# A change to a kernel

A Trainium2 kernel in raw Bass. Each change is traced through the code before it is run; then its result is given, and at the end why.

## The inputs

From the reference program:

~~~python
D_MODEL = 1024
BATCH = 1
SEQ = 256
DEPTH = 2
CHUNK = 64
N_META = 16
N_PAD = CHUNK - N_META
N_MIXERS = 2
RMS_EPS = 1e-6
L2_EPS = 1e-6
GDN_QK_HEADS = 8
GDN_V_HEADS = 16
GDN_HEAD_DIM = 128
GDN_CONV = 4
GDN_KEY_DIM = GDN_QK_HEADS * GDN_HEAD_DIM
GDN_VAL_DIM = GDN_V_HEADS * GDN_HEAD_DIM
GDN_QKV_DIM = 2 * GDN_KEY_DIM + GDN_VAL_DIM
GDN_IN = GDN_QKV_DIM + GDN_VAL_DIM + 2 * GDN_V_HEADS
ML_HEADS = 4
ML_QK_DIM = 128
ML_V_DIM = 256
ML_GATE_CAP = 15.0
ML_QK_TOT = ML_HEADS * ML_QK_DIM
ML_V_TOT = ML_HEADS * ML_V_DIM
ML_IN = 2 * ML_QK_TOT + 2 * ML_V_TOT + 2 * ML_HEADS
FFN_DIM = 2816
FFN_CONV = 3
N_GDN_LAYERS = (DEPTH + 1) // 2
N_ML_LAYERS = DEPTH // 2
MEM_LEN = 256
POOL_GROUPS = 4
POOL_WINDOWS = (2, 4, 8, 16)
POOL_WIDTH = D_MODEL // 2
POOL_GC = POOL_WIDTH // POOL_GROUPS
N_HEADS = 8
HEAD_DIM = 64
ATTN_WIDTH = N_HEADS * HEAD_DIM
IDX_HEADS = 8
IDX_DIM = 64
TOPK_MAX = 256
Q_BLOCK = 128
ATTN_SCALE = HEAD_DIM ** -0.5
MEM_HEADS = 4
MEM_HEAD_DIM = 128
def setup_inputs(seed=0):
    out = dict(first_inputs(seed))
    for name, value in second_inputs(seed + 1).items():
        if name != "x":
            out[name + "_2"] = value
    return out
def setup_inputs(seed=0):
    import zlib
    import numpy as np
    out = dict(_drawn_inputs(seed))
    spreads = {}
    factors = {'ffn_conv_b': 3.852,
     'norm_g_2': 7.088,
     'pool_scale_2': 8.0,
     'mem_norm_g_2': 8.0,
     'rel_bias_2': 2.898}
    for name, (base, spread) in spreads.items():
        noise = np.random.default_rng([zlib.crc32(name.encode()), seed]).standard_normal(out[name].shape)
        drawn = base * np.exp(spread * noise) if base else spread * noise
        out[name] = __import__('jax').numpy.asarray(drawn.astype(out[name].dtype))
    for name, factor in factors.items():
        out[name] = (out[name] * factor).astype(out[name].dtype)
    return out
~~~

## The kernel

This version passes the check below. Parts that the changes do not touch are left out, as marked.

~~~python
from contextlib import ExitStack
import numpy as np
import concourse.bass as bass
from concourse import mybir
F32 = mybir.dt.float32
F32R = mybir.dt.float32r
ALU = mybir.AluOpType
ACT = mybir.ActivationFunctionType
AX = mybir.AxisListType.X
D = 1024
KD = 8
T = 272
N = 256
# ... lines 14 to 81 left out
    def inc(self, *events, by=1):
        name = SEM.get(events[0][0], events[0][0])
        self.count[name] = self.count.get(name, 0) + by
        for e in events:
            self.value[e] = (name, self.count[name])
        return (events if self.dry else self.sem(name)), by
# ... lines 88 to 90 left out
    def wait_ge(self, *event):
        if self.dry:
            self.eng.due.append(event)
            return
        name, v = self.events.value[event]
        if self.seen.get(name, 0) < v:
            self.seen[name] = v
            self.eng.wait_ge(self.events.sem(name), v)
class Clock:
    def __init__(self, fixed, each, when):
        self.at, self.done, self.fixed, self.each, self.when = 0.0, 0.0, fixed, each, when
# ... lines 102 to 108 left out
    def then_inc(self, events, by):
        self.open[-1][3].extend(events)
# ... lines 111 to 139 left out
    def dma_start(self, out, in_):
        return self.spend(0.1 if not self.each else 0.6, 2.0 + 128 * size(out) * 4 / 380e3)
# ... lines 142 to 185 left out
def weave(flow, programs, clocks, start):
# ... lines 187 to 196 left out
    def spawn(*names):
        live.extend([n, pe.at] for n in names)
# ... lines 199 to 244 left out
def build(nc, arr):
    plan = []
    with ExitStack() as ctx:
        ev = Events(ctx, nc)
        inc = ev.inc
# ... lines 250 to 262 left out
        sq = sb("sq", [128, KD, T])
# ... lines 264 to 267 left out
        ARENA = 25152
        base = nc.sbuf_base
        arena = sb("arena", [128, ARENA])
        arenaR = nc.alloc_sbuf_tensor_at("arenaR", [128, ARENA], F32R, offset=base)
# ... lines 272 to 278 stand in the diff
            n = 1
            for s in shape:
                n *= s
            o = top[0] if at is None else at
            v = (arenaR if r else arena)[:, o:o + n]
            if at is None:
                top[0] += n
# ... lines 286 to 294 left out
        def V(name, i, p=128, n=1):
            o = VOFF[name] + i
            return vec[0:p, o:o + n]
# ... lines 298 to 308 left out
        def lmask(s, P):
            return bcm(C("lm", 16 * LV.index(s) + 16 * (s > 1), min(P, 32))[0:P], 4)
# ... lines 311 to 328 left out
        top[0] = 0
# ... lines 330 to 334 left out
        mark = top[0]
# ... lines 336 to 338 left out
        top[0] = mark
# ... lines 340 to 346 left out
        sqf = sq[:, :, :].rearrange("p a b -> p (a b)")
# ... lines 348 to 363 left out
        top[0] = 0
        fH, fL, ct = al(NF, T, r=True), al(NF, T, r=True), [al(T) for _ in range(6)]
        ftop = top[0]
        rrep = al(8, 511)
# ... lines 368 to 376 stand in the diff
        top[0] = 0
        mq = al(4, T)
# ... lines 379 to 398 left out
        top[0] = 0
# ... lines 400 to 428 left out
        gH, gL = al(KD, N, r=True, at=YB), al(KD, N, r=True, at=YB + 8 * N)
        mHs.append(al(KD, N, r=True, at=m2))
        mLs.append(al(KD, N, r=True, at=m1))
# ... lines 432 to 456 left out
        def tensor(pe, run, dry):
            w = Gate(pe, ev, dry)
            done = set()
# ... lines 460 to 464 left out
            def spawn(*names):
                if dry:
                    dry[-1](*names)
# ... lines 468 to 470 left out
            def until(*name):
                while dry and name not in done:
                    yield WAIT
# ... lines 474 to 973 left out
            def gdn():
# ... lines 975 to 980 left out
                for ph, tiles in enumerate(GDN_TILES):
                    if ph == 3:
                        yield from until("vuse", 0, 2)
                    def freed(m):
                        kind, x = tiles[m]
# ... lines 986 to 1118 left out
            def mlstm():
# ... lines 1120 to 1130 left out
                spawn(("mls",))
                d = dense("mli", ("ml_w_in", 0), cols[8:], KD, both(aH, aL), T, need, freed, m0=8)
                for m in range(8, 24):
                    for k in range(KD):
                        next(d)
                        if k == KD - 1:
                            if m in (11, 15):
                                done.add(("mv", (m - 8) // 4))
                            if m >= 16:
                                done.add(("og", m - 16))
# ... lines 1141 to 1143 left out
                yield from until("mls")
# ... lines 1145 to 1147 left out
                yield from mix_sums("ml", ("ml_w_out", 0), KD, both(hH[:, :, LATE:T], hL[:, :, LATE:T], N + 2), N + 2, need2)
            def mem():
# ... lines 1150 to 1155 left out
                for k in range(KD):
                    b = bg.get("mtr", k)
                    w.wait_ge("memx", 1)
                    for x in range(2):
                        t = tr(psum[b][:, x * 128:(x + 1) * 128], memx[:, x, k * 128:(k + 1) * 128])
                    t.then_inc(*inc(("mtr", k)))
                    yield 4.0
                    bg.put(b, ("memN", k))
# ... lines 1164 to 1169 stand in the diff
                    for h in range(8):
                        yield from room(bg, 1)
                        b = bg.get("ix", l, x, h)
# ... lines 1173 to 1181 left out
                    done.add(("madd", l, x))
            def heads(l, x, pi):
# ... lines 1184 to 1211 left out
            def mheads(l, x, pi):
# ... lines 1213 to 1238 left out
            def att(l, x):
# ... lines 1240 to 1244 left out
                spawn(("heads", l, x, 0), ("heads", l, x, 1))
                yield 0.1
                for pi in range(2):
                    yield from until("heads", l, x, pi)
# ... lines 1249 to 1257 left out
                done.add(("att", l, x))
            def matt(l, x):
                yield from until("att", l, 1)
                if x:
                    yield from until("matt", l, 0)
                yield from room(bg, 2)
                b = bg.get("mbo", l, x)
                spawn(("mheads", l, x, 0), ("mheads", l, x, 1))
                yield 0.1
                for pi in range(2):
                    yield from until("mheads", l, x, pi)
# ... lines 1269 to 1272 left out
                w.wait_ge("myt", l, x)
                for m in range(4):
                    t = tr(psum[b][:, m * 128:(m + 1) * 128], ytok[:, m * 128:(m + 1) * 128])
# ... lines 1276 to 1293 stand in the diff
                    return dense(name + str(l), key, [c0 + 128 * m for m in range(4)], KD, rhs, N, need, freed)
                def two(a):
                    freed = lambda m: [("mk" + ("a" if m % 2 else "d"), l, m)]
                    return dense(f"mk{l}", ("w_mem_kv_2", l), [128 * m for m in (a, a + 1)], KD, both(mHs[l], mLs[l], N), N,
# ... lines 1298 to 1305 left out
                yield from tokens(f"mv{l}", ("w_mem_kv_2", l), 512, mHs[l], mLs[l], mneed,
# ... lines 1307 to 1323 left out
                spawn(("index", l))
# ... lines 1325 to 1343 left out
                spawn(("matt", l, 0), ("matt", l, 1))
                yield from until("madd", l, 1)
                for br in range(3):
                    if br:
                        for x in range(2):
                            yield from until("att" if br == 1 else "matt", l, x)
                    for m in range(KD):
                        yield from dense(f"g{l}{br}", ("w_in_2", l), [4680 + br * D + 128 * m], KD, rhs, N, need,
# ... lines 1352 to 1358 left out
                                    w.wait_ge(f"y{br}", l, 1)
                        yield from dense(f"b{l}{br}", ("w_branch_2", l, br), [128 * m], 4, both(yH[br], yL[br], N), N, yneed,
                                         lambda m: [("bm", l, br, m)], m0=m)
# ... lines 1362 to 1369 stand in the diff
                    for k in range(KD):
                        next(d)
                        if k == KD - 1 and l == 0:
                            if m in (2, 4, 6):
                                stat("x0", m - 2, ("sqm", "x0", m - 2), N, buf=mixT, start=m == 2)
                            if m == 7:
                                stat("x0", 6, ("sqa", "x0", 6), N, buf=mixT)
# ... lines 1377 to 1384 stand in the diff
                    for k in range(KD):
                        w.wait_ge("sqp" if k % 4 == 3 else "sqa", "x1", k)
                        t = mm(psum[b][:, 0:1], mixT[:, k, x * 128:(x + 1) * 128], ones[:, 0:1], k == 0, k == KD - 1)
                    t.then_inc(*inc(("sum", x)))
                for k2 in range(2):
                    for x in range(2):
# ... lines 1391 to 1397 left out
                        for k in range(4):
                            w.wait_ge("xs", 4 * k2 + k)
                            t = tr(psum[b][:, k * 128:(k + 1) * 128], sq[:, 4 * k2 + k, x * 128:(x + 1) * 128])
                        t.then_inc(*inc(("fin", x, k2)))
            def main():
# ... lines 1403 to 1428 left out
                spawn(("rel",))
                add_norm("gdn", "f0n", T)
                yield from ffn("f0", 0, "f0n", T, 0)
                yield from until("rel")
                add_norm("f0", "mln", T)
                yield from mlstm()
                spawn(("mem",))
                add_norm("ml", "f1n", N + 2)
                yield from ffn("f1", 1, "f1n", N + 2, 2)
                yield from until("mem")
# ... lines 1439 to 1442 left out
                yield from second(0)
                yield from second(1)
# ... lines 1445 to 1451 stand in the diff
            def split(q):
                u, raw, hi, _ = splits(q)
# ... lines 1454 to 1456 left out
                act.activation(hi, raw, ACT.Copy, bias=0.0, scale=1.0).then_inc(*inc(("hi", q)))
            feed = Feed(split)
            def a(out, in_, f, bias=0.0, scale=1.0, accum=None):
                return act.activation(out, in_, f, bias=bias, scale=scale, accum_out=accum)
            def dummy():
# ... lines 1462 to 1464 left out
                a(dum[:, 0:1], V("one", 0), ACT.Sqrt).then_inc(*inc(("dum", dums[0])))
            def root(i, n, before):
# ... lines 1467 to 1469 left out
                a(ssr[:, 0:n], psum[0][:, 0:n], ACT.Sqrt, bias=V("eps", 0), scale=1.0 / D).then_inc(*inc(("ssq", i)))
            def scale(i, k, hs, g, n):
                w.wait_ge("php" if k >= 6 else "ph", i, k // 2)
                a(mixT[:, k, 0:n], hs[:, k, :], ACT.Copy, scale=V("norm_w" if i != "xn0" else "ng2", g + k)).then_inc(*inc(("sca", i, k)))
            def highs(i, n, x=mixT):
                for j in range(4):
                    s = slice(2 * j, 2 * j + 2)
                    w.wait_ge("nm", i, j)
                    a(aH[:, s, 0:n], x[:, s, 0:n], ACT.Copy).then_inc(*inc(("nhi", i, j)))
            def squares(i, hs, n, g):
                for j in range(4):
                    w.wait_ge("ph" if j < 3 else "php", i, j)
                    a(sq[:, 2 * j:2 * j + 2, 0:n], hs[:, 2 * j:2 * j + 2, :], ACT.Square).then_inc(*inc(("sqa", i, j)))
                scale(i, 0, hs, g, n)
                scale(i, 1, hs, g, n)
            def add_norm(mix, i, n):
                w.wait_ge("nS1", mix)
                a(tok("s1", n), psum[0][:, 0:GROUPS[n]], ACT.Sqrt, bias=V("eps", 0), scale=1.0 / D).then_inc(*inc(("ts1", mix)))
                w.wait_ge("tu", mix)
                a(tok("s2", n), tok(ENERGY[mix][1], n), ACT.Sqrt, bias=V("eps", 0), scale=1.0 / D).then_inc(*inc(("ts2", i)))
# ... lines 1490 to 1495 left out
            def mix_sums(name, K, n, gi):
                dummy()
                for m in range(KD):
                    for k in range(K):
                        feed.take(128)
                        if k == K - 1:
                            b = ps(name, m)[:, 0:n]
                            w.wait_ge("tile", name, m)
                            a(sq[:, m, 0:n], b, ACT.Square).then_inc(*inc(("nsq", name, m)))
                            a(mixT[:, m, 0:n], b, ACT.Copy, scale=V("norm_w", gi + m)).then_inc(*inc(("nmx", name, m)))
                            a(sc[:, m, 0:n], b, ACT.Square, scale=V("norm_w", gi + m)).then_inc(*inc(("nsc", name, m)))
                        yield
            def mix_out(name, K, n, gi):
                dummy()
                for m in range(KD):
                    for k in range(K):
                        feed.take(128)
                        if k == K - 1:
                            w.wait_ge("tile", name, m)
                            a(mixT[:, m, 0:n], ps(name, m)[:, 0:n], ACT.Copy, scale=V("norm_w", gi + m))
                            a(sq[:, m, 0:n], ps(name, m)[:, 0:n], ACT.Square).then_inc(*inc(("mxs", name, m), ("sqa", name, m)))
                        yield
            def gates():
# ... lines 1519 to 1524 left out
                a(gx[d, :], b[d, 0:T], ACT.Identity, bias=V("dtb", 0)[d]).then_inc(*inc(("ga2",)))
# ... lines 1526 to 1531 left out
                a(gl[d, :], gl[d, :], ACT.Ln, bias=V("one", 0)[d]).then_inc(*inc(("gac", 2)))
# ... lines 1533 to 1540 left out
            def vtr(g):
                for c, (o, P) in enumerate(TT):
# ... lines 1543 to 1545 left out
                    a(vtok[0:P, c, :], ps("vtr", g, c)[0:P, :], ACT.Copy).then_inc(*inc(("vtok", g, c)))
                    yield
            def core(g):
# ... lines 1549 to 1552 left out
                a(sq[:, 0:4, :], qkT[g % 3][:, :, :], ACT.Square).then_inc(*inc(("tsq", g)))
# ... lines 1554 to 1556 left out
                for c, (o, P) in enumerate(TT):
                    b = ps("ss", g)
                    a(rqk[0:P, c, 0:2], b[0:P, c * 4:c * 4 + 2], ACT.Sqrt, bias=V("eps128", 0, P), scale=128.0)
                    a(rqk[0:P, c, 2:4], b[0:P, c * 4 + 2:c * 4 + 4], ACT.Sqrt, bias=V("eps", 0, P)).then_inc(*inc(("rqs", g, c)))
                for _ in range(3):
                    yield
                for j in range(2):
                    w.wait_ge("kT2p", g, j)
                    a(kT2s[g % 3][:, j, :], ps("kT2", g, j)[:, 0:T], ACT.Copy).then_inc(*inc(("kT2", g, j)))
# ... lines 1566 to 1634 left out
            def gdn():
                yield
                for ph, tiles in enumerate(GDN_TILES):
# ... lines 1638 to 1650 left out
                    for m, (kind, x) in enumerate(tiles):
                        for k in range(KD):
                            feed.take(128)
                            if k == KD - 1:
# ... lines 1655 to 1666 left out
                                else:
                                    gz = x // 4
                                    if x % 2:
# ... lines 1670 to 1675 left out
                                        a(zT[gz][:, x % 4, :], ps(f"gdn{ph}", m)[:, 0:T], ACT.Copy).then_inc(*inc(("zc", x)))
# ... lines 1677 to 1681 left out
                for g in range(4):
# ... lines 1683 to 1689 left out
                    a(oH[:, x, :], oT[:, x, :], ACT.Copy).then_inc(*inc(("oH", g)))
            def ffn(name, n, drop, layer):
                def later(m):
# ... lines 1693 to 1695 left out
                    if m >= 2 and m % 2 == 0 or m == 2 * NF - 1:
                        j = (m - 1) // 2
                        w.wait_ge("fm", name, j)
                        a(fH[:, j, 0:n], ct[(2 * j + 1) % 6][:, 0:n], ACT.Copy).then_inc(*inc(("fH", name, j)))
                yield from lead(3)
                for m, c0 in enumerate(FFN_COLS):
# ... lines 1702 to 1709 left out
                    a(ct[m % 6][:, 0:n], ps(name + "u", m)[:, 0:n], ACT.Identity, bias=V("fb", layer * 44 + x),
                      scale=V("fconv", layer * 132 + 3 * x + 2)).then_inc(*inc(("fi", name, m)))
# ... lines 1712 to 1716 left out
            def mls():
# ... lines 1718 to 1735 left out
                def products(ci):
# ... lines 1737 to 1747 left out
                    a(f8[0:Pi, ci, 4, :], f8[0:Pi, ci, 4, :], ACT.Sqrt, bias=V("eps", 0, Pi), scale=1.0 / 256).then_inc(*inc(("pq", ci)))
                    yield
                def back(ci):
                    oi, Pi = TT[ci]
                    w.wait_ge("pf", ci, 1)
                    for h in (1, 3):
                        x = hh[ci % 2][0:Pi, h, :]
                        a(x, x, ACT.Copy, scale=f8[0:Pi, ci, 5, h:h + 1]).then_inc(*inc(("hn", ci, h)))
                    yield
                    for h in range(4):
                        if ci == 2:
                            w.wait_ge("hT", 2, h, 1)
                            a(hH[:, 2 * h:2 * h + 2, :], hT[:, 2 * h:2 * h + 2, :], ACT.Copy).then_inc(*inc(("hH", h)))
# ... lines 1761 to 1767 left out
            def mlstm():
# ... lines 1769 to 1777 left out
                a(lf[0:4, :], lf[0:4, :], ACT.Ln, bias=V("one", 0, 4)).then_inc(*inc(("lfl",)))
                w.wait_ge("tile", "mli", 0)
                a(mq[:, 0, :], ps("mli", 0)[:, 0:T], ACT.Copy, scale=128.0 ** -0.5).then_inc(*inc(("mqa", 0)))
                for m in range(1, 24):
                    for k in range(KD):
                        feed.take(128)
                        if k == KD - 1:
# ... lines 1785 to 1787 left out
                            if m < 4:
                                a(mq[:, m, :], b[:, 0:T], ACT.Copy, scale=128.0 ** -0.5).then_inc(*inc(("mqa", m)))
                            elif 8 <= m < 16 and m % 2:
                                a(mv[:, m - 8, :], b[:, 0:T], ACT.Copy).then_inc(*inc(("mva", m)))
# ... lines 1792 to 1794 left out
                yield from mix_sums("ml", KD, N + 2, 40)
            def mem():
                junk = memN.rearrange("p a b -> p (a b)")
                yield
                for x in range(2):
                    w.wait_ge("mem", 1)
                    a(junk[:, x * D:(x + 1) * D], memx[:, x, :], ACT.Square, accum=mst[:, x:x + 1]).then_inc(*inc(("mss", x)))
                    yield
                w.wait_ge("mss", 1)
                a(mst[:, 2:4], mst[:, 0:2], ACT.Sqrt, bias=V("eps", 0), scale=1.0 / D).then_inc(*inc(("msq",)))
# ... lines 1805 to 1813 stand in the diff
                        n = 8 * x + h
                        if n >= 2:
                            w.wait_ge("ia", l, (n - 2) // 8, (n - 2) % 8)
# ... lines 1817 to 1821 left out
            def heads(l, x, pi):
                Wd = 128 * (x + 1)
                for h in range(pi, 8, 2):
# ... lines 1825 to 1828 left out
                    if h % 2:
                        w.wait_ge("pt", l, x, h)
                        a(pT[pi][:, 0:x + 1, :], four(ps("pt", l, x, h)[:, 0:Wd], x + 1), ACT.Copy).then_inc(*inc(("pTa", l, x, h)))
                    yield
                    yield
            def mheads(l, x, pi):
                for h in range(pi, 4, 2):
# ... lines 1836 to 1839 left out
                    if h % 2:
                        w.wait_ge("mpt", l, x, h)
                        a(pT[pi][:, 0:2, :], four(ps("mpt", l, x, h)[:, 0:N], 2), ACT.Copy).then_inc(*inc(("mpTa", l, x, h)))
                    yield
                    yield
            def att(l, x):
                yield
                yield
                sl = slice(x * 128, (x + 1) * 128)
                w.wait_ge("yz", l, x)
                a(yH[1][:, :, sl], four(ytok), ACT.Copy).then_inc(*inc(("yHa", l, x)))
            def matt(l, x):
                yield
                yield
# ... lines 1854 to 1866 stand in the diff
                        for k in range(KD):
                            feed.take(128)
                            if k == KD - 1 and (m % 2 or f != ACT.Copy):
# ... lines 1870 to 1872 left out
                def tokens(name, dst):
                    for k in range(KD):
                        feed.take(512)
                        if k == KD - 1:
                            w.wait_ge("tile", f"{name}{l}", 1)
                            a(dst[:, 1, :], ps(f"{name}{l}", 1)[:, :], ACT.Copy).then_inc(*inc((("mvta" if name == "mv" else "ava"), l)))
# ... lines 1879 to 1881 left out
                yield from four_(f"mk{l}", mkT, ms=(0, 1))
                if l == 0:
                    squares("xn0", xT, N, 0)
                yield from four_(f"mk{l}", mkT, ms=(2, 3))
# ... lines 1886 to 1897 left out
                a(iwT[0:8, :], ps(f"iw{l}")[0:8, 0:N], ACT.Copy, scale=(64.0 ** -0.5) * (8.0 ** -0.5)).then_inc(*inc(("iwT", l)))
# ... lines 1899 to 1907 left out
                for g in range(4):
                    feed.take(128)
                    w.wait_ge("zp", l, g)
                    a(yH[0][:, g, :], zz[:, g, :], ACT.Copy).then_inc(*inc(("yHp", l, g)))
                    yield
                ng = 0
                for br in range(3):
                    for m in range(KD):
# ... lines 1916 to 1925 left out
                        for k in range(4):
                            feed.take(128)
                            if k == 3 and br == 2:
                                w.wait_ge("pm", l, 2, m)
                                a(gH[:, m, :], sq[:, m, 0:N], ACT.Copy).then_inc(*inc(("gH", l, m)))
                            yield
                        ng += 1
                for m in range(KD):
                    for k in range(KD):
                        feed.take(128)
                        if k == KD - 1:
# ... lines 1937 to 1939 left out
                            if l == 0:
                                a(xg[:, m, :], xT[:, m, :], ACT.Copy, scale=V("ng2", 8 + m)).then_inc(*inc(("sca", "x0", m)))
                            else:
                                a(sq[:, m, 0:N], xT[:, m, :], ACT.Copy, scale=V("fg2", m)).then_inc(*inc(("xs", m)))
                        yield
            def last():
                for x in range(2):
                    w.wait_ge("sum", x)
                    a(rx[:, x:x + 1], ps("sum", x)[:, 0:1], ACT.Sqrt, bias=V("eps", 0), scale=1.0 / D).then_inc(*inc(("rxs", x)))
                for k2 in range(2):
                    for x in range(2):
                        o_ = fin[:, x, k2 * 512:(k2 + 1) * 512]
                        if x:
                            w.wait_ge("rx", 1)
                            w.wait_ge("fin", 1, k2)
                            a(o_, ps("fin", 1, k2)[:, :], ACT.Copy, scale=rx[:, 3:4]).then_inc(*inc(("fina", k2)))
# ... lines 1956 to 1958 left out
                        act.dma_start(arr["out"][0, x * 128:(x + 1) * 128, k2 * 512:(k2 + 1) * 512], o_).then_inc(*inc(("stored", x, k2), by=16))
                w.wait_ge("stored", 1, 1)
            def main():
                act.dma_start(cst[:, 0:256], arr["cst"][:, 0:256]).then_inc(*inc(("ld", 0), by=16))
                act.dma_start(vec[:, :], arr["vec"]).then_inc(*inc(("ld",), by=16))
                w.wait_ge("ld")
                dummy()
                for k in range(KD):
                    w.wait_ge("hs0", k)
                    if k % 4 != 3:
                        a(sq[:, k, :], hsT[:, k, :], ACT.Square).then_inc(*inc(("sqa", "in", k)))
                    a(mixT[:, k, :], hsT[:, k, :], ACT.Copy, scale=V("norm_w", k)).then_inc(*inc(("sca", "in", k)))
# ... lines 1971 to 1974 left out
                a(gx[0:1, :], psum[0][0:1, 0:T], ACT.Copy).then_inc(*inc(("nar",)))
# ... lines 1976 to 1982 left out
                add_norm("ml", "f1n", N + 2)
# ... lines 1984 to 1986 left out
                last()
            def rel():
# ... lines 1989 to 1995 stand in the diff
                u, raw, hi, lo = splits(q)
                if low_on(q) == "lo_dve":
                    w.wait_ge("hi", q)
                    dve.tensor_tensor(lo, raw, hi.bitcast(F32), ALU.subtract).then_inc(*inc(("lo_dve", q)))
            feed = Feed(split)
            def tt(out, x, y, op):
                return dve.tensor_tensor(out, x, y, op)
            def stt(out, x, s, y, op0, op1):
                return dve.scalar_tensor_tensor(out=out, in0=x, scalar=s, in1=y, op0=op0, op1=op1)
            def ts(out, x, s1, op0, s2=None, op1=None):
                if op1 is None:
                    return dve.tensor_scalar(out, x, s1, None, op0)
                return dve.tensor_scalar(out, x, s1, s2, op0, op1)
# ... lines 2009 to 2015 left out
            def norm(i, n, x=mixT):
                root(i, n)
                r2 = bcm(rsts[RST[i]][:, 0:n], 2)
                def low(j):
                    w.wait_ge("nhi", i, j)
                    tt(pair(aL, j, n), pair(x, j, n), pair(aH, j, n).bitcast(F32), ALU.subtract).then_inc(*inc(("nlo", i, j)))
# ... lines 2022 to 2038 left out
                def add(j):
                    w.wait_ge("pmm", i, j)
                    tt(hs[:, 2 * j:2 * j + 2, :], hs[:, 2 * j:2 * j + 2, :], pair(mixT, j, n), ALU.add).then_inc(*inc(("ph", i, j)))
# ... lines 2042 to 2047 left out
            def add_norm(mix, i, n, hs, g):
# ... lines 2049 to 2061 left out
                ts(u, u, 0.0, ALU.max).then_inc(*inc(("tu", mix)))
# ... lines 2063 to 2066 left out
                def add(j):
                    w.wait_ge("pmm", i, j)
                    tt(hs[:, 2 * j:2 * j + 2, :], hs[:, 2 * j:2 * j + 2, :], pair(mixT, j, n), ALU.add).then_inc(*inc(("ph", i, j)))
# ... lines 2070 to 2075 left out
                def low(j):
                    w.wait_ge("nhi", i, j)
                    tt(pair(aL, j, n), pair(mixT, j, n), pair(aH, j, n).bitcast(F32), ALU.subtract).then_inc(*inc(("nlo", i, j)))
# ... lines 2079 to 2111 left out
            def gates():
# ... lines 2113 to 2119 left out
                ts(gT[d, :], gx[d, :], nea[d, :], ALU.mult, s2=-1.0, op1=ALU.mult).then_inc(*inc(("gd1",)))
# ... lines 2121 to 2403 left out
            def mls():
# ... lines 2405 to 2447 left out
                def back(ci):
                    oi, Pi = TT[ci]
                    w.wait_ge("pf", ci, 1)
                    for h in (0, 2):
                        x = hh[ci % 2][0:Pi, h, :]
                        ts(x, x, f8[0:Pi, ci, 5, h:h + 1], ALU.mult).then_inc(*inc(("hnd", ci, h)))
                    yield
                    for h in range(4):
# ... lines 2456 to 2461 left out
                        if ci == 2:
                            w.wait_ge("hH", h)
                            s = slice(2 * h, 2 * h + 2)
                            tt(hL[:, s, :], hT[:, s, :], hH[:, s, :].bitcast(F32), ALU.subtract).then_inc(*inc(("hL", h)))
# ... lines 2466 to 2472 left out
            def mlstm():
                ts(gb15[0:4, :], V("gb", 0, 4, 2), 1.0 / 15, ALU.mult).then_inc(*inc(("tgb",)))
                yield from lead(3)
                w.wait_ge("lfl")
                ts(lf[0:4, :], lf[0:4, :], -1.0, ALU.mult).then_inc(*inc(("lfn",)))
# ... lines 2478 to 2482 left out
                stt(cc[0:4, :], li[0:4, :], 15.0, bb[0:4, :], ALU.mult, ALU.subtract).then_inc(*inc(("cc",)))
# ... lines 2484 to 2498 left out
                yield from mix_sums("ml", KD, N + 2, hsT[:, :, LATE:T])
            def mem():
# ... lines 2501 to 2507 left out
                for x in range(2):
                    ts(memx[:, x, :], memx[:, x, :], mst[:, 4 + x:5 + x], ALU.mult).then_inc(*inc(("memx", x)))
# ... lines 2510 to 2512 left out
                for k in range(KD):
                    w.wait_ge("mtr", k)
# ... lines 2515 to 2526 stand in the diff
                    if x:
                        w.wait_ge("madd", l, 0)
# ... lines 2529 to 2542 left out
                    ts(madd[x], a_, MARK, ALU.not_equal, s2=NEG, op1=ALU.mult).then_inc(*inc(("madd", l, x)))
            def heads(l, x, pi):
# ... lines 2545 to 2558 left out
            def mheads(l, x, pi):
                for h in range(pi, 4, 2):
# ... lines 2561 to 2563 left out
                    ts(sm[:, 36 + h:37 + h], sm[:, 32 + h:33 + h], 128.0 ** -0.5, ALU.mult).then_inc(*inc(("mms", l, x, h)))
# ... lines 2565 to 2570 left out
            def att(l, x):
# ... lines 2572 to 2580 left out
                sl = slice(x * 128, (x + 1) * 128)
# ... lines 2582 to 2585 left out
                tt(yL[1][:, :, sl], four(ytok), yH[1][:, :, sl].bitcast(F32), ALU.subtract).then_inc(*inc(("y1", l, x)))
            def matt(l, x):
# ... lines 2588 to 2596 left out
                sl = slice(x * 128, (x + 1) * 128)
                w.wait_ge("mytr", l, x)
                w.wait_ge("zma", l, 3)
# ... lines 2600 to 2614 stand in the diff
                    for m in ms:
                        for k in range(KD):
                            feed.take(128)
# ... lines 2618 to 2655 left out
                for g in range(4):
# ... lines 2657 to 2660 left out
                    tt(src[:, g, 0:n], src[:, g, 0:n], V("invc", 16 * g, 128, n), ALU.mult).then_inc(*inc(("pc", l, g)))
                    w.wait_ge("pc", l, g)
                    tt(dst[:, g, 0:n], src[:, g, 0:n], zz[:, g, 0:n], ALU.subtract).then_inc(*inc(("pd", l, g)))
                yield from four_("zm", zmT, mixed=False)
                for g in range(4):
# ... lines 2666 to 2668 left out
                    stt(zz[:, g, :], ps("pw", l, g)[:, 0:N], V("psc", 4 * l + g), pool_z[:, g, :], ALU.mult, ALU.mult).then_inc(*inc(("zp", l, g)))
                    w.wait_ge("yHp", l, g)
                    tt(yL[0][:, g, :], zz[:, g, :], yH[0][:, g, :].bitcast(F32), ALU.subtract).then_inc(*inc(("y0", l, g)))
                    yield
                ng = 0
                for br in range(3):
                    for m in range(KD):
# ... lines 2676 to 2678 left out
                        for k in range(4):
                            feed.take(128)
                            if k == 3:
# ... lines 2682 to 2684 left out
                                if br == 0:
                                    tt(sq[:, m, 0:N], b, gate[ng % 2], ALU.mult).then_inc(*inc(("bm", l, br, m)))
# ... lines 2687 to 2690 left out
                                if br == 2:
                                    w.wait_ge("gH", l, m)
                                    tt(gL[:, m, :], sq[:, m, 0:N], gH[:, m, :].bitcast(F32), ALU.subtract).then_inc(*inc(("gL", l, m)))
# ... lines 2694 to 2702 left out
            def last():
# ... lines 2704 to 2707 left out
                for k2 in range(2):
                    w.wait_ge("fin", 0, k2)
                    ts(fin[:, 0, k2 * 512:(k2 + 1) * 512], ps("fin", 0, k2)[:, :], rx[:, 2:3], ALU.mult).then_inc(*inc(("find", k2)))
            def main():
# ... lines 2712 to 2726 left out
                add_norm("ml", "f1n", N + 2, hsT[:, :, LATE:T], 48)
                yield from ffn("f1", N + 2, 1)
                yield from second(0)
# ... lines 2730 to 2736 stand in the diff
                u, raw, hi, lo = splits(q)
                if low_on(q) == "lo_pool":
                    w.wait_ge("hi", q)
                    pool.tensor_tensor(lo, raw, hi.bitcast(F32), ALU.subtract).then_inc(*inc(("lo_pool", q)))
            feed = Feed(split)
            def tt(out, x, y, op):
                return pool.tensor_tensor(out, x, y, op)
            def pair(x, j, n):
                return x[:, 2 * j:2 * j + 2, 0:n]
            def norm(i, n, x=mixT):
                for j in (1, 3):
                    w.wait_ge("nhi", i, j)
                    tt(pair(aL, j, n), pair(x, j, n), pair(aH, j, n).bitcast(F32), ALU.subtract).then_inc(*inc(("nlop", i, j)))
            def residual(mix, i, n, hs, weight, g):
# ... lines 2751 to 2756 left out
                for k in (6, 7):
                    tt(mixT[:, k, 0:n], hs[:, k, :], V(weight, g + k).broadcast_to([128, n]), ALU.mult).then_inc(*inc(("scp", i, k)))
# ... lines 2759 to 2763 left out
            def mix_sums(name, K, n):
                for m in range(KD):
                    for k in range(K):
                        feed.take(128)
                        if k == K - 1 and 1 <= m <= 5:
                            for q, (src, e) in enumerate(((sq, "nsq"), (sc, "nsc"), (sb2, "nsb"))):
# ... lines 2770 to 2774 left out
            def mix_out(name, K, n):
                for m in range(KD):
                    for k in range(K):
                        feed.take(128)
                        if k == K - 1 and m in (1, 3, 5):
                            w.wait_ge("sqa", name, m)
                            tt(sq[:, m - 1, 0:n], sq[:, m - 1, 0:n], sq[:, m, 0:n], ALU.add).then_inc(*inc(("sqm", name, m - 1)))
# ... lines 2782 to 2790 left out
            def steps(n):
                return lambda *a: iter([None] * n)
# ... lines 2793 to 2832 left out
            def gdn():
# ... lines 2834 to 2857 left out
                tt(oL[:, 12:16, :], oT[:, 12:16, :], oH[:, 12:16, :].bitcast(F32), ALU.subtract).then_inc(*inc(("oLp", 3)))
            def ffn(name, n, drop):
                def later(m):
# ... lines 2861 to 2864 left out
                    if m >= 2 and m % 2 == 0 or m == 2 * NF - 1:
                        j = (m - 1) // 2
                        w.wait_ge("fH", name, j)
                        tt(fL[:, j, 0:n], ct[(2 * j + 1) % 6][:, 0:n], fH[:, j, 0:n].bitcast(F32), ALU.subtract).then_inc(*inc(("fLp", name, j)))
# ... lines 2869 to 2879 left out
            def rel():
                pool.dma_start(relb[0:32, :], arr["rel_bias_2"]).then_inc(*inc(("rb", 0), by=16))
                pool.dma_start(hot[0:32, :], arr["hot"]).then_inc(*inc(("rb",), by=16))
                yield
                yield
                for h in range(8):
                    if h < 7:
                        yield
                    w.wait_ge("rrep", h)
                    pool.dma_start(scr[h], rrep[:, h, :]).then_inc(*inc(("r1", h), by=16))
            def mem():
# ... lines 2891 to 2901 stand in the diff
                for h in range(pi, 8, 2):
                    w.wait_ge("madd", l, x)
# ... lines 2904 to 2912 left out
            def second(l):
# ... lines 2914 to 2917 left out
                if l == 0:
                    w.wait_ge("tile", "f1", 7)
                    w.wait_ge("r1", 7)
                    pool.dma_start(bias0, skew(255, 128)).then_inc(*inc(("bias", 0), by=16))
                    pool.dma_start(bias1, skew(127, 256)).then_inc(*inc(("bias",), by=16))
# ... lines 2923 to 2953 left out
                for br in range(3):
                    for m in range(KD):
                        yield from plain(KD)
                        for k in range(4):
                            feed.take(128)
                            if k == 3 and br:
                                w.wait_ge("bm", l, br, m)
                                w.wait_ge(*(("pm", l, br - 1, m) if br == 2 else ("bm", l, 0, m)))
                                tt(sq[:, m, 0:N], sq[:, m, 0:N], pbuf[ng % 2], ALU.add).then_inc(*inc(("pm", l, br, m)))
# ... lines 2963 to 2970 stand in the diff
                        if k == KD - 1:
                            if m % 4 == 3:
# ... lines 2973 to 2980 left out
            def mlstm():
# ... lines 2982 to 2987 left out
                yield from mix_sums("ml", KD, N + 2)
            def main():
                for k in range(KD):
                    if k % 4 == 3:
                        w.wait_ge("hs0", k)
                        tt(sq[:, k, :], hsT[:, k, :], hsT[:, k, :], ALU.mult).then_inc(*inc(("sqp", "in", k)))
# ... lines 2994 to 3000 left out
                yield from ffn("f1", N + 2, 2)
                yield from second(0)
# ... lines 3003 to 3009 stand in the diff
            for c in (1, 2):
                e = ("xl", 1) if c == 1 else ("xl",)
                sp.dma_start(xt[:, c, :], arr["x"][0, (c - 1) * 128:c * 128, :]).then_inc(*inc(e, by=16))
            sp.dma_start(cst[:, 256:], arr["cst"][:, 256:]).then_inc(*inc(("ld2",), by=16))
            for u in range(NUNIT):
# ... lines 3015 to 3019 left out
                sp.dma_start(ring[:, u % NSLOT, :], wst[u]).then_inc(*inc((f"slab{u % NSLOT}", u), by=16))
# ... lines 3021 to 3136 left out
~~~

## The check

Each version is built for the chip and then run in the instruction-level simulator with its race detector on. The run must end, and the outputs must be finite and agree with the reference within bounds. A version can fail by a data race, a semaphore race, a deadlock, NaN or inf, wrong values, a read of memory that it has not written, or a refusal by the build. The simulator fills memory that was never written with NaN and refuses most reads of bytes that still belong to an earlier tile.

## Change 1, to the kernel above

~~~diff
--- before.py
+++ after.py
@@ -272,7 +272,7 @@
         rx = sb("rx", [128, 4])
         psum = [ctx.enter_context(nc.psum_tensor(f"ps{i}", [128, 512], F32)) for i in range(8)]
         scr = nc.dram_tensor("rel_scratch", [8, 128, 511], F32, kind="Internal").ap()
-        mscr = nc.dram_tensor("mem_scratch", [128, KD, N], F32, kind="Internal").ap()
+        mscr = [nc.dram_tensor(f"mem_scratch{x}", [128, KD, N], F32R, kind="Internal").ap() for x in range(2)]
         wst = nc.dram_tensor("wst", [NUNIT, 128, UNIT], F32, kind="ExternalInput").ap()
         top = [0]
         def al(*shape, r=False, at=None):
@@ -368,9 +368,12 @@
         relb = al(8)
         hot = al(511)
         top[0] = ftop
+        mtop = top[0]
         memx = al(2, D)
         memN = al(KD, N)
         mst = al(8)
+        m1raw = memx.rearrange("p a (b c) -> p (a b) c", c=N)
+        m1cut = arenaR[:, mtop:mtop + 2 * D].rearrange("p (a b) -> p a b", b=N)
         YB = ARENA - 16 * N
         assert top[0] <= YB
         mHs, mLs = [al(KD, N, r=True, at=YB)], [al(KD, N, r=True, at=YB + KD * N)]
@@ -1164,6 +1167,7 @@
                 yield 8.0
                 for k in range(KD):
                     yield 4.0
+                yield 4.0
                 done.add(("mem",))
             def index(l):
                 for x, Wd in ((0, 128), (1, 256)):
@@ -1276,18 +1280,12 @@
                 t.then_inc(*inc(("mytr", l, x)))
                 bg.put(b, ("myz", l, x))
                 done.add(("matt", l, x))
-            def regain():
-                yield 9.0
-                for k in range(KD):
-                    if k % 2:
-                        yield 1.0
-                done.add(("regain",))
             def second(l):
                 i = "xn0" if l == 0 else "x0"
                 rhs = both(aH, aL, N)
                 need = lambda k, part="lo": norm_ready(i, k, part)
                 def mneed(k, part="lo"):
-                    w.wait_ge("mL", l, k)
+                    w.wait_ge(*(("mload", k >= 4) if l else ("mL", 0, k)))
                 def four_(name, c0, key=("w_in_2", l)):
                     silu = name in ("za", "pz", "zm")
                     freed = lambda m: [(name + ("d" if m % 2 == 0 and not silu else "a"), l, m)]
@@ -1362,8 +1360,6 @@
                 give_back()
                 def gneed(k, part="lo"):
                     w.wait_ge("gL", l, k)
-                if l == 0:
-                    spawn(("regain",))
                 d = dense(f"x{l}", ("w_out_2", l), [128 * m for m in range(KD)], KD, both(gH, gL, N), N, gneed,
                           lambda m: [("x", l, m)])
                 for m in range(KD):
@@ -1377,8 +1373,6 @@
                         yield
                 for _ in d:
                     pass
-                if l == 0:
-                    yield from until("regain")
             def last():
                 for x in range(2):
                     b = bg.get("sum", x)
@@ -1445,7 +1439,7 @@
                 last()
                 assert feed.u + 1 == NUNIT and feed.col == UNIT, (feed.u, feed.col)
             run({"main": main, "gates": gates, "core": core, "vtr": vtr, "inv": inv, "tri": tri, "out": out, "rel": rel, "mls": mls,
-                 "mem": mem, "index": index, "heads": heads, "mheads": mheads, "att": att, "matt": matt, "regain": regain})
+                 "mem": mem, "index": index, "heads": heads, "mheads": mheads, "att": att, "matt": matt})
         def scalar(act, run, dry):
             w = Gate(act, ev, dry)
             dums, squared = [0], []
@@ -1805,9 +1799,12 @@
                 for _ in range(3 + KD + 1):
                     yield
                 for k in range(KD):
+                    w.wait_ge("mg", 1, k)
+                    a(m1cut[:, 2 * (k % 4) + 1, :], m1raw[:, 2 * (k % 4), :], ACT.Copy).then_inc(*inc(("mH", 1, k)))
                     w.wait_ge("mg", 0, k)
                     a(mHs[0][:, k, :], memN[:, k, :], ACT.Copy).then_inc(*inc(("mH", 0, k)))
                     yield
+                yield
             def index(l):
                 for x, Wd in ((0, 128), (1, 256)):
                     for h in range(8):
@@ -1854,13 +1851,6 @@
                 sl = slice(x * 128, (x + 1) * 128)
                 w.wait_ge("myz", l, x)
                 a(yH[2][:, :, sl], four(ytok), ACT.Copy).then_inc(*inc(("yHm", l, x)))
-            def regain():
-                yield
-                for k in range(KD):
-                    w.wait_ge("mg", 1, k)
-                    a(mHs[1][:, k, :], sq[:, k, 0:N], ACT.Copy).then_inc(*inc(("mH", 1, k)))
-                    if k % 2:
-                        yield
             def second(l):
                 def four_(name, dst, f=ACT.Copy, ms=range(4)):
                     for m in ms:
@@ -1989,7 +1979,7 @@
                 for _ in range(9):
                     yield
             run({"main": main, "gates": gates, "core": core, "vtr": vtr, "inv": inv, "tri": tri, "out": out, "rel": rel, "mls": mls,
-                 "mem": mem, "index": index, "heads": heads, "mheads": mheads, "att": att, "matt": matt, "regain": regain})
+                 "mem": mem, "index": index, "heads": heads, "mheads": mheads, "att": att, "matt": matt})
         def vector(dve, run, dry):
             w = Gate(dve, ev, dry)
             def split(q):
@@ -2515,12 +2505,19 @@
                     cp(memN[:, k, :], ps("mtr", k)[:, 0:N]).then_inc(*inc(("memN", k)))
                     yield
                 for k in range(KD):
-                    w.wait_ge("mw")
                     w.wait_ge("memN", k)
+                    w.wait_ge("mtr", 7)
+                    if k >= 4:
+                        w.wait_ge("ms", k - 4)
+                    x = 2 * (k % 4)
+                    ts(m1raw[:, x, :], memN[:, k, :], V("mg2", 8 + k), ALU.mult).then_inc(*inc(("mg", 1, k)))
                     ts(memN[:, k, :], memN[:, k, :], V("mg2", k), ALU.mult).then_inc(*inc(("mg", 0, k)))
+                    w.wait_ge("mH", 1, k)
+                    tt(m1cut[:, x, :], m1raw[:, x, :], m1cut[:, x + 1, :].bitcast(F32), ALU.subtract).then_inc(*inc(("mL", 1, k)))
                     w.wait_ge("mH", 0, k)
                     tt(mLs[0][:, k, :], memN[:, k, :], mHs[0][:, k, :].bitcast(F32), ALU.subtract).then_inc(*inc(("mL", 0, k)))
                     yield
+                yield
             def index(l):
                 for x, Wd in ((0, 128), (1, 256)):
                     a_ = acc[:, 0:Wd]
@@ -2600,15 +2597,6 @@
                 tt(four(ytok), four(ps("mytr", l, x)[:, :]), zmT[:, :, sl], ALU.mult).then_inc(*inc(("myz", l, x)))
                 w.wait_ge("yHm", l, x)
                 tt(yL[2][:, :, sl], four(ytok), yH[2][:, :, sl].bitcast(F32), ALU.subtract).then_inc(*inc(("y2", l, x)))
-            def regain():
-                yield
-                for k in range(KD):
-                    w.wait_ge("ml")
-                    ts(sq[:, k, 0:N], sq[:, k, 0:N], V("mg2", 8 + k), ALU.mult).then_inc(*inc(("mg", 1, k)))
-                    w.wait_ge("mH", 1, k)
-                    tt(mLs[1][:, k, :], sq[:, k, 0:N], mHs[1][:, k, :].bitcast(F32), ALU.subtract).then_inc(*inc(("mL", 1, k)))
-                    if k % 2:
-                        yield
             def second(l):
                 def four_(name, dst, ms=range(4), mixed=True):
                     tile = name if name[-1] in "01" else name + str(l)
@@ -2730,7 +2718,7 @@
                 yield from second(1)
                 last()
             run({"main": main, "gates": gates, "core": core, "vtr": vtr, "inv": inv, "tri": tri, "out": out, "rel": rel, "mls": mls,
-                 "mem": mem, "index": index, "heads": heads, "mheads": mheads, "att": att, "matt": matt, "regain": regain})
+                 "mem": mem, "index": index, "heads": heads, "mheads": mheads, "att": att, "matt": matt})
         def gpsimd(pool, run, dry):
             w = Gate(pool, ev, dry)
             def split(q):
@@ -2891,11 +2879,13 @@
                 w.wait_ge("nRb", "f1n")
                 for x in range(2):
                     pool.dma_start(memx[:, x, :], arr["mem_2"][0, x * 128:(x + 1) * 128, :]).then_inc(*inc(("mem", x), by=16))
-                for _ in range(14):
-                    yield
-                w.wait_ge("memN", 7)
-                pool.dma_start(mscr, memN).then_inc(*inc(("mw",), by=16))
-                for _ in range(1 + KD):
+                for _ in range(16):
+                    yield
+                for k in range(KD):
+                    x = 2 * (k % 4)
+                    w.wait_ge("mL", 1, k)
+                    pool.dma_start(mscr[0][:, k, :], m1cut[:, x + 1, :]).then_inc(*inc(("ms", k, 0), by=16))
+                    pool.dma_start(mscr[1][:, k, :], m1cut[:, x, :]).then_inc(*inc(("ms", k), by=16))
                     yield
             def heads(l, x, pi):
                 Wd = 128 * (x + 1)
@@ -2963,8 +2953,12 @@
                             yield
                         ng += 1
                 if l == 0:
-                    w.wait_ge("gL", l, 7)
-                    pool.dma_start(sq[:, :, 0:N], mscr).then_inc(*inc(("ml",), by=16))
+                    w.wait_ge("ms", 7)
+                    w.wait_ge("tile", "b02", 7)
+                    for x in range(2):
+                        k = slice(4 * x, 4 * x + 4)
+                        pool.dma_start(mHs[1][:, k, :], mscr[0][:, k, :]).then_inc(*inc(("mload", x, 0), by=16))
+                        pool.dma_start(mLs[1][:, k, :], mscr[1][:, k, :]).then_inc(*inc(("mload", x), by=16))
                 for m in range(KD):
                     for k in range(KD):
                         feed.take(128)
@@ -3003,7 +2997,7 @@
                 yield from second(1)
             run({"main": main, "gates": gates, "core": core, "vtr": steps(3), "inv": inv, "tri": tri, "out": steps(6), "rel": rel,
                  "mls": steps(200), "mem": mem, "index": steps(40), "heads": heads, "mheads": steps(20), "att": steps(2),
-                 "matt": steps(2), "regain": steps(9)})
+                 "matt": steps(2)})
         def sync(sp, dry):
             w = Gate(sp, ev, dry)
             sp.dma_start(xt[0:16, 0, :], arr["meta_tokens"]).then_inc(*inc(("xl", 0), by=16))
~~~

### Trace

1. The diff, hunk by hunk.
   - DRAM `mscr` becomes a list of two F32R tensors [128, 8, 256].
   - `mtop`, `m1raw` (a float32 view of `memx`) and `m1cut` (the same bytes in `arenaR`) appear.
   - Tensor: `mem` gains one yield, `regain` goes, and `mneed` for l=1 waits on `("mload", k >= 4)`.
   - Scalar: `mem` writes the high part into `m1cut`, and `regain` goes.
   - Vector: `mem` scales into `m1raw` and subtracts into `m1cut`, with a wait on `("ms", k - 4)`. Its `regain` goes.
   - Pool: `mem` issues two stores per k on `ms`. `second(0)` issues four loads on `mload`.
   - The `run` tables lose `regain`.

2. Do the views match? NF is 2816/128 = 22, so `fH` and `fL` take 22*272 = 5984 each and `ct` takes 6*272 = 1632. `ftop` is 13600. `memx` covers 13600 to 15648, `memN` runs to 17696 and `mst` to 17704, below YB = 25152-4096 = 21056. `m1raw` is [128, 8, 256], with row a*4+b at offset 256*(4a+b). `m1cut` is 2048 elements from `mtop`, cut into eight rows of 256. The rows coincide, and `arenaR` sits at the arena's offset.

3. Slots by hand. For k=0, x=0: raw in row 0, high in row 1, low back into row 0. For k=3 rows 6 and 7 are used. For k=4 rows 0 and 1 return, and for k=7 rows 6 and 7 again. All indices are in range.

4. Could the first scale overwrite `memx` before the transposes read it? Vector waits on `("mtr", 7)`, attached to the last transpose, and earlier matmuls complete in program order. The scalar `Square` reads of `memx` come before `mst` feeds the scaling `ts`, through `mss` and `msq`. That is ordered.

5. Chain inside one k. Vector increments `mg 1 k`, then `mg 0 k`, then waits on `mH 1 k`. Scalar waits on `mg 1 k`, writes `mH 1 k`, then takes `mg 0 k`. The orders agree, so no cycle exists. The low `tt` reads row x and writes row x at equal addresses, elementwise. Its input written by Vector itself is covered, since `mH 1 k` follows `mg 1 k`. The first `ts` reads `memN[:, k, :]` and the second reads the same slice and replaces it in place, with no wait between them.

6. Reuse for k=4. Vector must not write row 0, nor Scalar row 1, before the stores of k=0 have read them. Vector has `w.wait_ge("ms", k - 4)`, and Scalar's write follows `mg 1 4`, so it inherits that wait. What does the wait prove?
   `inc` takes the semaphore name from `events[0][0]`, so `("ms", k, 0)` and `("ms", k)` for every k count on one semaphore, whatever `SEM` maps it to. If nothing else counts there, `("ms", 0)` is 32, `("ms", 1)` is 64, `("ms", 3)` is 128 and `("ms", 7)` is 256.

7. Which increments can be outstanding at the wait for 32? Pool waits only on `("mL", 1, k)` before each pair. Vector reaches k=4 after doing `mL 1 1`, `mL 1 2` and `mL 1 3`, so Pool may have issued the pairs of k=1, 2 and 3 already. Nothing makes Pool wait on `ms 0` before issuing k=1. Eight DMAs can be in flight on the counter, up to 128 increments, while Vector waits for 32.
   The Trainium skill's DMA page says each of up to 16 engines adds its own +1 independently, and that with two DMAs in flight on one semaphore a later one's early completions can fill the count for an earlier one. Thus 32 can be met with increments of the k=1 stores while a share of k=0 is still reading rows 0 and 1. The same holds at k=5, 6 and 7 for 64, 96 and 128.

8. Does some other wait close this? Between `mL 1 0` and the k=4 scale, Vector waits on `memN`, `mtr 7`, `mH 1` and `mH 0`, none of which depends on a store. Pool issue order does not help, since nothing orders DMAs across the 16 engines. The yields shape only the woven program order. The suspicion stands.

9. The printed DMA users behave differently. Scalar waits on `("mem", 1)`, the total, even for x=0. `rel` stores are met by `("r1", 7)`, the total. Slabs get a semaphore per slot, `f"slab{u % NSLOT}"`. The waits on `xl` and on several others lie in lines left out.

10. The loads. Pool waits on `("ms", 7)`, the full total of 256, so the DRAM read follows all stores. It then issues four DMAs on `mload` with no wait between. Values are `("mload", 0, 0)` 16, `("mload", 0)` 32, `("mload", 1, 0)` 48 and `("mload", 1)` 64. `k >= 4` gives False or True, which equal 0 and 1 as keys, so the lookup works. For k=0 to 3 of l=1 the tensor queue waits for 32, while the x=1 DMAs may already be adding. That is a second wait of the same kind. By then much time has passed, but no line orders it.

11. Destination of the loads. `gL 0 7` went from Pool and `("tile", "b02", 7)` came in. The bases `m1` and `m2` are in lines left out, so older readers of those bytes cannot be checked.

12. Types. Stores and loads are F32R to F32R, and the skill treats a float32r destination as a cast, legal only from GpSimd. Pool issues all of them. The data were already rounded when written to `m1cut`.

13. Deadlock check. Pool's store k needs `mL 1 k`, and Vector's k needs store k-4, so the dependence runs backwards only. Scalar, Vector and Tensor `mem` each gain one yield, and Pool goes from 14+1+8 = 23 to 16+8 = 24, so the programs stay in step. `regain` is removed from every printed `run` table.

14. Weighing. Arithmetic, shapes and the dependence order hold. The fault met first is the wait on `("ms", 0)` at k=4, a partial count on a semaphore that up to eight unordered DMAs increment. The `mload` wait repeats it later. A data race on rows 0 and 1 follows from the same cause, but the ambiguous wait is the direct form. The forecast is a semaphore race.

Verdict before the run: it fails with a semaphore race (chance of passing: 12 in 100).

### Result

The version failed with a semaphore race.

~~~text
SemaphoreRace: DVE (I-6769) waits for semaphore $127 s_ms >= 32, which can be met by Pool (I-548) (incremented it to 16), Pool (I-549) (incremented it to 32) and also by Pool (I-571) (incremented it to 112), Pool (I-572) (incremented it to 128): on hardware the wait may pass after either.
~~~

## Trying a fix

Step 7 found this fault: DVE's `s_ms >= 32` is `("ms", 0)`, counted from I-548 and I-549, while I-571 and I-572, ending at 112 and 128, are the k=3 pair. Pool must issue each pair after the previous total. Step 10's partial `mload` wait needs the full count.

~~~diff
--- before.py
+++ after.py
@@ -1286,5 +1286,5 @@
                 need = lambda k, part="lo": norm_ready(i, k, part)
                 def mneed(k, part="lo"):
-                    w.wait_ge(*(("mload", k >= 4) if l else ("mL", 0, k)))
+                    w.wait_ge(*(("mload", 1) if l else ("mL", 0, k)))
                 def four_(name, c0, key=("w_in_2", l)):
                     silu = name in ("za", "pz", "zm")
@@ -2884,4 +2884,6 @@
                 for k in range(KD):
                     x = 2 * (k % 4)
+                    if k:
+                        w.wait_ge("ms", k - 1)
                     w.wait_ge("mL", 1, k)
                     pool.dma_start(mscr[0][:, k, :], m1cut[:, x + 1, :]).then_inc(*inc(("ms", k, 0), by=16))
~~~

Every `ms` increment beyond a waited value now follows the increments that the wait counted, and the only `mload` wait is for the total of 64. No semaphore or byte of memory is added, and Pool waits only for its own earlier stores, so no cycle arises. The added waits can shift the woven order. The main risk is a race hidden so far at the load destinations, whose bases `m1` and `m2` are not printed. Chance of passing: 80 in 100.

The patched version passed the check.

The run confirms that no race is left on `s_ms` or `mload`; the patched version was not run on a chip. The patch cures the fault with more order than the reuse of rows needs: the pairs of neighbouring k no longer overlap, and for l=1 the matmuls of k=0 to 3 also wait for the x=1 loads. The `mload` hunk was not tested alone. The printed code shows no other place to mend.

## Why change 1 failed

The Trainium skill's DMA page states the rule: a DMA's 16 increments come from engines that finish independently, so a partial count over several DMAs in flight does not show that the first has landed.

Before the change, `mw` and `ml` each counted a single DMA and were waited for in full.

A chip could be harmed: late engines may still read rows 0 and 1 of `m1cut` when Vector and Scalar overwrite them. The corruption itself was not run.

The trace in hindsight. The forecast was right, and steps 6 and 7 decided it. Step 8 found nothing printed that closes it. The doubt in step 6 about `SEM` is settled by the name `s_ms` and the counts in the message.

The second fault in step 10, the wait for 32 on `mload` with four DMAs issued, was not reached by the failing run. The patched version lacks it, since `mneed` now waits for 64, the total.

Step 4's `msq` link and step 11's `m1` and `m2` rest on left-out lines. "By then much time has passed" in step 10 is a guess.

To carry over. When a change makes several DMAs share a semaphore, list every DMA that can be issued before each wait is met. A wait for a partial count is sound only if each increment that it does not count is ordered after the wait or after the increments that it counts. Otherwise wait for the total, hold back the later DMAs, or give each reused slot its own semaphore.
